# A change to a kernel

A Trainium2 kernel in raw Bass. Each change is traced through the code before it is run; then its result is given, and at the end why.

## The inputs

From the reference program:

~~~python
D_MODEL = 1024
BATCH = 1
SEQ = 256
DEPTH = 2
HEAD_DIM = 64
ROPE_THETA = 10000.0
NORM_EPS = 1e-6
N_MIXERS = 2
N_MOD = 6
A_Q_HEADS = D_MODEL // HEAD_DIM
A_KV_HEADS = A_Q_HEADS // 4
A_RADIUS = 128
B_GROUPS = ((128, 1), (512, 4), (2048, 16))
B_HEADS = D_MODEL // (2 * HEAD_DIM)
N_EXPERTS = 16
N_EXPERT_GROUPS = 4
TOP_K = 2
D_EXPERT = D_MODEL // 2
N_A_LAYERS = (DEPTH + 1) // 2
N_B_LAYERS = DEPTH // 2
kernel_name = 'hybrid_window_dilated_moe_encoder'
_drawn_inputs = setup_inputs
def setup_inputs(seed: int = 0) -> dict:
    key = jax.random.key(seed)
    ks = jax.random.split(key, 18)
    def nrm(k, shape, scale):
        return jax.random.normal(k, shape, jnp.float32) * scale
    x = nrm(ks[0], (BATCH, SEQ, D_MODEL), 1.0)
    c = nrm(ks[1], (BATCH, D_MODEL), 1.0)
    positions = jnp.arange(SEQ, dtype=jnp.int32)[None, :] + jax.random.randint(ks[2], (BATCH, 1), 0, 4096, dtype=jnp.int32)
    ada_w = nrm(ks[3], (DEPTH, D_MODEL, N_MOD * D_MODEL), 0.5 * D_MODEL ** -0.5)
    ada_b = nrm(ks[4], (DEPTH, N_MOD * D_MODEL), 0.02)
    norm_mix_g = 1.0 + nrm(ks[5], (DEPTH, D_MODEL), 0.05)
    norm_ffn_g = 1.0 + nrm(ks[6], (DEPTH, D_MODEL), 0.05)
    a_w_qkv = nrm(ks[7], (N_A_LAYERS, D_MODEL, (A_Q_HEADS + 2 * A_KV_HEADS) * HEAD_DIM), D_MODEL ** -0.5)
    a_w_o = nrm(ks[8], (N_A_LAYERS, A_Q_HEADS * HEAD_DIM, D_MODEL), (A_Q_HEADS * HEAD_DIM) ** -0.5)
    a_sink = nrm(ks[9], (N_A_LAYERS, A_Q_HEADS), 1.0)
    b_w_qkv = nrm(ks[10], (N_B_LAYERS, D_MODEL, len(B_GROUPS) * 3 * B_HEADS * HEAD_DIM), D_MODEL ** -0.5)
    b_w_o = nrm(ks[11], (N_B_LAYERS, B_HEADS * HEAD_DIM, D_MODEL), (B_HEADS * HEAD_DIM) ** -0.5)
    router_w = nrm(ks[12], (D_MODEL, N_EXPERTS), D_MODEL ** -0.5)
    router_bias = nrm(ks[13], (N_EXPERTS,), 0.01)
    exp_w_gate = nrm(ks[14], (DEPTH, N_EXPERTS, D_MODEL, D_EXPERT), D_MODEL ** -0.5)
    exp_w_up = nrm(ks[15], (DEPTH, N_EXPERTS, D_MODEL, D_EXPERT), D_MODEL ** -0.5)
    exp_w_down = nrm(ks[16], (DEPTH, N_EXPERTS, D_EXPERT, D_MODEL), D_EXPERT ** -0.5)
    final_norm_g = 1.0 + nrm(ks[17], (D_MODEL,), 0.05)
    return {'x': x, 'c': c, 'positions': positions, 'ada_w': ada_w, 'ada_b': ada_b,
            'norm_mix_g': norm_mix_g, 'norm_ffn_g': norm_ffn_g,
            'a_w_qkv': a_w_qkv, 'a_w_o': a_w_o, 'a_sink': a_sink,
            'b_w_qkv': b_w_qkv, 'b_w_o': b_w_o,
            'router_w': router_w, 'router_bias': router_bias,
            'exp_w_gate': exp_w_gate, 'exp_w_up': exp_w_up, 'exp_w_down': exp_w_down,
            'final_norm_g': final_norm_g}
def setup_inputs(seed=0):
    import zlib
    import numpy as np
    out = dict(_drawn_inputs(seed))
    spreads = {}
    factors = {'a_sink': 8.0}
    for name, (base, spread) in spreads.items():
        noise = np.random.default_rng([zlib.crc32(name.encode()), seed]).standard_normal(out[name].shape)
        drawn = base * np.exp(spread * noise) if base else spread * noise
        out[name] = __import__('jax').numpy.asarray(drawn.astype(out[name].dtype))
    for name, factor in factors.items():
        out[name] = (out[name] * factor).astype(out[name].dtype)
    return out
~~~

## The kernel

This version passes the check below. Parts that the changes do not touch are left out, as marked.

~~~python
from contextlib import ExitStack
import numpy as np
import concourse.bass as bass
from concourse import mybir
ALU = mybir.AluOpType
ACT = mybir.ActivationFunctionType
F32 = mybir.dt.float32
I32 = mybir.dt.int32
AX_X = mybir.AxisListType.X
P = 128
S, D = 256, 1024
NT = S // P
KD = D // P
# ... lines 14 to 17 left out
E, GRP = 16, 4
F = 512
KF = F // P
C = 64
PAIRS = E // 2
TOP_K = 2
X_BLOCKS = S * TOP_K // C - 1
RING = 6
SLOT = 4096
# ... lines 27 to 56 left out
def plan_loads():
# ... lines 58 to 61 left out
    order += [("moe", 0, j) for j in range(3 * E)]
# ... lines 63 to 67 left out
    order += [("moe", 1, j) for j in range(3 * E)]
    return order
ORDER = plan_loads()
LOAD = {name: n for n, name in enumerate(ORDER)}
# ... lines 72 to 90 left out
GATHERS = PAIRS + 1
# ... lines 92 to 95 left out
class Own:
    def __init__(self, eng, sem):
        self.eng, self.sem, self.n, self.turn = eng, sem, 0, 0
    def __call__(self, ins):
        self.n += 1
        ins.then_inc(self.sem, 1)
        self.eng.wait_ge(self.sem, self.turn + self.n)
def build(nc, x, c, positions, ada_w, ada_b, norm_mix_g, norm_ffn_g, a_w_qkv, a_w_o, a_sink, b_w_qkv,
          b_w_o, router_w, router_bias, exp_w_gate, exp_w_up, exp_w_down, final_norm_g, const, mask, out):
    ctx = ExitStack()
    with ctx:
        def sb(name, shape, dt=F32):
            return ctx.enter_context(nc.sbuf_tensor(name, shape, dt))
        def sem(name):
            return ctx.enter_context(nc.semaphore(name))
        ring = [sb(f"ring{s}", [P, SLOT]) for s in range(RING)]
        shared = sb("shared", [P, 3 * SLOT])
        xs = sb("xs", [P, NT, D])
# ... lines 114 to 116 left out
        gate_b = sb("gate_b", [P, D])
# ... lines 118 to 120 left out
        yxg = sb("yxg", [P, 2 * D])
        ye = yxg[:, 0:D]
        xg = yxg[:, D:2 * D].rearrange("p (k s) -> p k s", s=P)
        acc_pool = yxg[:, 0:D]
        bias_b = sb("bias_b", [P, D])
        eg = bias_b[:, 0:F]
        sg = bias_b[:, F:D]
        aT = sb("aT", [P, KF, P])
# ... lines 129 to 131 left out
        x_part = sb("x_part", [P, KD * C])
        x_xg = x_part[:, :].rearrange("p (k s) -> p k s", s=C)
# ... lines 134 to 141 left out
        rw = sb("rw", [P, KD, E])
        rbias = sb("rbias", [P, E])
# ... lines 144 to 149 left out
        sel = sb("sel", [P, NT, E])
        wgt = sb("wgt", [P, NT, E + 2])
        slot = sb("slot", [P, NT, E + 2])
        blk = sb("blk", [P, 2, 2 * X_BLOCKS + 1], I32)
        ps = ctx.enter_context(nc.psum_tensor("ps", [P, 8, 512], F32))
# ... lines 155 to 162 left out
        kT_1 = yxg[:, 0:1024].rearrange("p (c t) -> p c t", t=S)
        vv_1 = yxg[:, 1024:2048].rearrange("p (t n) -> p t n", t=NT)
        def qkv_of(layer, group):
            if layer == 0:
                return qT_all, kT_0, vv_0
            return qT_all[:, 4 * (group % 2):4 * (group % 2) + 4, :], (kT_0, kT_1)[group % 2], (vv_0, vv_1)[group % 2]
        pT = [area(6144 + 512 * b, 512) for b in range(2)]
        o_all = area(7168, 3072)
        products = area(9216, 1024)
        msk = area(10240, N_MASK)
        STEPS = B_GRPS * B_HEADS
        nm = area(11776, STEPS * NT).rearrange("p (s t) -> p s t", t=NT)
        den = area(11824, STEPS * NT).rearrange("p (s t) -> p s t", t=NT)
        esk = area(11872, A_HEADS * NT).rearrange("p (s t) -> p s t", t=NT)
        mx = area(11904, NT)
        aw = area(11906, 3 * STEPS * NT).rearrange("p (j s t) -> p j s t", j=3, t=NT)
        rt = area(0, 320).rearrange("p (j n) -> p j n", j=10)
        rr = area(320, 128).rearrange("p (j n) -> p j n", j=4)
        xb = area(448, 144).rearrange("p (j n) -> p j n", j=6)
# ... lines 182 to 187 stand in the diff
        shift_row = x_part[:, 2 * KD * E + E:2 * KD * E + 2 * E]
        oA = o_all[:, 0:2048].rearrange("p (t n) -> p t n", t=NT)
        oB = o_all.rearrange("p (g t n) -> p g t n", g=B_GRPS, t=NT)
        xnf = xn[:, :, :, :].rearrange("p t k n -> p (t k n)")
        rope1, rope2 = xnf[:, 0:512], xnf[:, 512:1024]
        sm = [area(4096, 512), area(4608, 512)]
        pr = [area(5120, 512), area(5632, 512)]
        score_bank = [ps[:, 0, :], ps[:, 1, :]]
        p_bank = [ps[:, 2, :], ps[:, 3, :]]
        o_bank = ps[:, 4, 0:NT * HD]
        qk_bank = ps[:, 5, :]
        roped_sb = [xnf[:, 1024 + 512 * b:1536 + 512 * b] for b in range(2)]
        oT = hT
        yacc = hT[:, :, :].rearrange("p k s -> p (k s)").rearrange("p (t n) -> p t n", t=NT)
        junk = area(4096, 2048).rearrange("p (t n) -> p t n", t=NT)
        xT = hT
        x_gate, x_up, x_down = (area(SLOT * j, SLOT) for j in range(3))
        ang, turns, raw, k1, k2 = (area(7168 + 64 * j, 64) for j in range(5))
        ct = area(7488, 2 * KD).rearrange("p (j k) -> p j k", j=2)
        landed = [sem(f"landed{s}") for s in range(RING)]
        s_const, s_x, s_c, s_misc, s_bias, s_out = (sem(n) for n in (
            "const_landed", "x_landed", "c_landed", "misc_landed", "gate_bias_landed", "out_stored"))
        s_mask, s_mask_again = sem("mask_landed"), sem("mask_landed_again")
        dve_step, act_step = sem("dve_step"), sem("act_step")
        c_exp, c_silu, angles, tables = sem("c_exp"), sem("c_silu"), sem("angles"), sem("rope_tables")
        ada_read, ada_read_pool, pool_step = sem("ada_read"), sem("ada_read_pool"), sem("pool_step")
        mod_out, mod_read = sem("mod_out"), sem("mod_read")
        squared, var_ready, std_ready = sem("squared"), sem("var_ready"), sem("std_ready")
        xn_ready, xn_turned = sem("xn_ready"), sem("xn_turned")
        hT_dve, hT_act = sem("hT_dve"), sem("hT_act")
        x_turned, xT_act, xT_dve, shift_summed = sem("x_turned"), sem("xT_act"), sem("xT_dve"), sem("shift_summed")
        projected, rope_read, roped = sem("projected"), sem("rope_read"), sem("roped")
        v_copied, qk_turned, qk_copied = sem("v_copied"), sem("qk_turned"), sem("qk_copied")
        scored, masked, negmax, exped = sem("scored"), sem("masked"), sem("negmax"), sem("exped")
        sink_exped, p_turned, pT_copied = sem("sink_exped"), sem("p_turned"), sem("pT_copied")
        pv_done, o_copied = sem("pv_done"), sem("o_copied")
        merge_in, merge_exped, o_ready = sem("merge_in"), sem("merge_exped"), sem("o_ready")
        o_turned, oT_dve, oT_act = sem("o_turned"), sem("oT_dve"), sem("oT_act")
        mixed, x_updated = sem("mixed"), sem("x_updated")
        rstd_ready, scaled, out_dve, out_act = sem("rstd_ready"), sem("scaled"), sem("out_dve"), sem("out_act")
        logits_scaled = sem("logits_scaled")
        logits, logits_exped, routed = sem("logits"), sem("logits_exped"), sem("routed")
        ranked, counted = sem("ranked"), sem("counted")
        picked, pw_ready, pw_turned, pwT_ready = sem("picked"), sem("pw_ready"), sem("pw_turned"), sem("pwT_ready")
        gathered, xg_ready = sem("gathered"), sem("xg_ready")
        gate_done, up_done, gate_exped, a_ready = sem("gate_done"), sem("up_done"), sem("gate_exped"), sem("a_ready")
# ... lines 234 to 240 stand in the diff
            return ring[LOAD[name] % RING]
        def arrived(eng, name):
            n = LOAD[name]
            eng.wait_ge(landed[n % RING], 16 * (n // RING + 1))
        def last_use(name):
            kind, layer = name[0], name[1]
            if kind == "ada":
                reads = [(ada_read, 12 * layer + 4 * name[2] + name[3] + 1)]
                return reads + ([(ada_read_pool, name[3] + 1)] if name[1:3] == POOL_PART else [])
            if kind == "qkv":
                return [(projected, 2 + UNITS.index((layer, name[2], 0, {2: "kv"}.get(name[2], "q") if layer == 0 else
                                                    "qkv"[name[2] % 3])))]
            if kind == "wo":
                return [(mixed, 4 * layer + 4)]
            part, pairs = name[2] % 6 // 2, PAIRS * layer + name[2] // 6 + 1
            return [((gate_done, up_done, down_done)[part], pairs * (1, 1, 2)[part])]
        def source(name):
            kind, layer = name[0], name[1]
            if kind == "ada":
                part, j = name[2], name[3]
                return ada_w[layer].rearrange("(p k) n -> p k n", k=KD)[:, 2 * j:2 * j + 2,
                                                                     2048 * part:2048 * part + 2048]
            if kind == "qkv":
                w = (a_w_qkv, b_w_qkv)[layer][0].rearrange("(p k) n -> p k n", k=KD)
                at = 512 * name[2]
                if layer == 1:
                    at = 1536 * (name[2] // 3) + 512 * (name[2] % 3)
                return w[:, :, at:at + 512]
            w = (a_w_o, b_w_o)[layer][0].rearrange("(c p) n -> p c n", p=P)
            return w[:, 4 * name[2]:4 * name[2] + 4, :]
        def expert_source(layer, e, part):
            w = (exp_w_gate, exp_w_up, exp_w_down)[part][layer][bass.ds(e, 1)]
            if part == 2:
                return w.rearrange("e (c p) n -> p (e c) n", p=P)
            return w.rearrange("e (p k) f -> p (e k) f", k=KD)
        def as_chunks(t, n):
# ... lines 277 to 282 stand in the diff
        def units_between(group):
            return {k: RUNS[1, group + 1][0][n] for k, n in BETWEEN_1.items()} if group < B_GRPS - 1 else {}
        block = ctx.enter_context(nc.Block())
        @block.sync
        def _(sp):
            def load(name):
                n = LOAD[name]
                if n >= RING:
                    for done in last_use(ORDER[n - RING]):
                        sp.wait_ge(*done)
                t = slot_of(name)
                width = {"ada": 2048, "qkv": 512, "wo": D}[name[0]]
                sp.dma_start(as_chunks(t, width), source(name)).then_inc(landed[n % RING], 16)
            def load_experts(layer):
                base = LOAD[("moe", layer, 0)]
                def one_pair(i, first):
                    for j in range(6):
                        n = base + j
                        if first:
# ... lines 302 to 307 left out
                        sp.dma_start(as_chunks(ring[n % RING], D if j // 2 == 2 else F),
                                     expert_source(layer, i * 2 + j % 2, j // 2))\
                          .then_inc(landed[n % RING], 16)
                one_pair(0, True)
                with sp.Fori(1, PAIRS) as i:
# ... lines 313 to 331 left out
        def _(act):
# ... lines 333 to 346 left out
            def gate_bias(layer, vector):
                act.dma_start(bias_b[:, :], ada_b[layer, D * vector:D * vector + D].partition_broadcast(P))\
# ... lines 349 to 379 left out
            def norm_before_ffn(layer):
                n = 2 * layer + 1
                fetch_sqrt()
                for t in range(NT):
                    act.wait_ge(x_updated, 2 * n + t - 1)
                    act.activation(junk[:, t], xs[:, t], ACT.Square, accum_out=ss[:, t:t + 1]).then_inc(squared, 1)
                    if t == 0:
                        for b in range(2):
                            act.wait_ge(x_turned, 4 * layer + b + 1)
                            act.activation(xT[:, 4 * b:4 * b + 4, 0:P], ps[:, b, :].rearrange("p (k t) -> p k t", t=P),
                                           ACT.Copy).then_inc(xT_act, 1)
                act.wait_ge(var_ready, n + 1)
                act.activation(std[:, :], ss[:, :], ACT.Sqrt).then_inc(std_ready, 1)
            def copy_v(u):
# ... lines 394 to 396 left out
                if kind == "kv":
                    act.wait_ge(rope_read, ropes_before(u) + 1)
                    src, dst = ps[:, 6 + u % 2, 256:512], vv[:, t, 0:256]
                else:
                    src, dst = ps[:, 6 + u % 2, :], vv[:, t, :]
                act.activation(dst, src, ACT.Copy).then_inc(v_copied, 1)
            def copy_qk(u):
# ... lines 404 to 407 left out
                if kind == "q":
                    first = 4 * chunk if layer == 0 else 0
                    dst = qT[:, first:first + 4, t * P:(t + 1) * P]
                else:
                    dst = kT[:, :, t * P:(t + 1) * P]
                act.activation(dst, qk_bank.rearrange("p (c t) -> p c t", t=P), ACT.Copy).then_inc(qk_copied, 1)
# ... lines 414 to 420 left out
            def copy_pT(s):
# ... lines 422 to 426 left out
                act.activation(pT[s % 2][:, 0:n], p_bank[s % 2][:, 0:n], ACT.Copy).then_inc(pT_copied, 1)
# ... lines 428 to 454 left out
            def copy_oT(layer):
                for b in (range(4) if layer == 0 else range(2)):
                    if b % 2:
                        act.wait_ge(o_turned, (0, 4)[layer] + b + 1)
                        act.activation(oT[:, 2 * b:2 * b + 2, :], ps[:, b, :].rearrange("p (c t) -> p c t", t=S),
                                       ACT.Copy).then_inc(oT_act, 1)
            def experts(layer):
                act.wait_ge(logits_scaled, layer + 1)
                act.activation(rt[:, 0], rt[:, 9], ACT.Exp, scale=-1.0).then_inc(logits_exped, 1)
                q0 = PAIRS * layer
                blocks_here = extra_block_count(act, layer)
                def pair(i, first):
                    act.wait_ge(gate_done, i + (q0 + 1))
                    act.activation(eg[:, :], ps[:, 2, :], ACT.Exp, scale=-1.0).then_inc(gate_exped, 1)
                    act.wait_ge(a_turned, i + (q0 + 1))
                    act.activation(aT[:, :, :].rearrange("p f s -> p (f s)"), ps[:, 2, :], ACT.Copy).then_inc(aT_ready, 1)
                    if not first:
                        act.wait_ge(scattered, i * 4 + 4 * q0)
                    for h in range(2):
                        act.wait_ge(down_done, i * 2 + (2 * q0 + h + 1))
                        act.activation(ye[:, 512 * h:512 * h + 512], ps[:, 4 + h, :], ACT.Copy).then_inc(y_copied, 1)
# ... lines 476 to 491 stand in the diff
                act.reg_add(blocks, blocks, 1)
            norm(0)
            rotary_tables()
            modulate(0)
            for u in RUNS[0, 0][0][:4]:
                unit(u)
            heads(RUNS[0, 0][1], BETWEEN_0, {3: lambda: copy_qk(4), 5: lambda: copy_qk(5), 9: lambda: next_gate_bias(0)})
            copy_oT(0)
            norm_before_ffn(0)
            experts(0)
            norm(2)
            gate_bias(1, 2)
            modulate(1)
            for u in RUNS[1, 0][0]:
                unit(u)
            for g in range(B_GRPS):
                heads(RUNS[1, g][1], units_between(g), {4: lambda: next_gate_bias(1)} if g == 1 else {})
            act.wait_ge(merge_in, 1)
# ... lines 510 to 513 left out
            act.wait_ge(a_turned, 2 * PAIRS)
            act.wait_ge(e_added, blocks)
# ... lines 516 to 519 left out
            act.activation(yacc[:, 1], yacc[:, 1], ACT.Copy, scale=rstd[:, 1:2]).then_inc(out_act, 1)
        @block.gpsimd
        def _(pool):
            own = Own(pool, pool_step)
            pool.wait_ge(c_silu, 1)
            for k in range(KD):
                layer, part = POOL_PART
                name = ("ada", layer, part, k // 2)
                w = as_chunks(slot_of(name), 2048)[:, k % 2, D:2 * D]
                if k % 2 == 0:
                    arrived(pool, name)
                if k == 0:
                    ins = pool.tensor_scalar(acc_pool, w, sc[:, 0:1], None, ALU.mult)
                else:
                    own(pool.tensor_scalar(products, w, sc[:, k:k + 1], None, ALU.mult))
                    ins = pool.tensor_tensor(acc_pool, acc_pool, products, ALU.add)
                if k % 2:
                    ins.then_inc(ada_read_pool, 1)
                    pool.wait_ge(ada_read_pool, k // 2 + 1)
# ... lines 539 to 545 stand in the diff
                    pool.dma_start(msk, mask).then_inc(s_mask_again, 16)
                pool.wait_ge(logits, layer + 1)
# ... lines 548 to 561 stand in the diff
            own(dve.memset(wgt[:, :, :], 0.0))
            dve.memset(slot[:, :, :], -1.0).then_inc(e_added, 1)
            def sign(ins, s, value):
                ins.then_inc(s, 1)
                dve.wait_ge(s, value)
            dve.wait_ge(c_exp, 1)
            own(dve.tensor_scalar(ct[:, 1], ct[:, 0], 1.0, None, ALU.add))
            own(dve.reciprocal(ct[:, 0], ct[:, 1]))
            sign(dve.tensor_tensor(sc[:, :], cc[:, :], ct[:, 0], ALU.mult), c_silu, 1)
            def rotary_angles():
                dve.wait_ge(s_const, 80)
                own(dve.tensor_copy(posf[:, :], posi[:, :]))
                for t in range(NT):
                    own(dve.tensor_scalar(raw[:, t * HALF:(t + 1) * HALF], cst[:, INVF:INVF + HALF], posf[:, t:t + 1], None,
                                          ALU.mult))
                for dst, lead in ((ang, 0.25), (turns, 0.0)):
                    own(dve.tensor_scalar(k1, raw, 1.0 / (2 * np.pi), lead, ALU.mult, ALU.add))
                    own(dve.tensor_scalar(k2, k1, ROUND, None, ALU.add))
                    own(dve.tensor_scalar(k1, k2, ROUND, None, ALU.subtract))
                    own(dve.scalar_tensor_tensor(dst, k1, -TWO_PI_HI, raw, ALU.mult, ALU.add))
                    own(dve.scalar_tensor_tensor(k2, k1, -TWO_PI_MID, dst, ALU.mult, ALU.add))
                    own(dve.scalar_tensor_tensor(dst, k1, -TWO_PI_LO, k2, ALU.mult, ALU.add))
                    own(dve.tensor_scalar(k2, dst, lead * 2 * np.pi, PI_SAFE, ALU.add, ALU.min))
                    dve.tensor_scalar(dst, k2, -PI_SAFE, None, ALU.max).then_inc(angles, 1)
            def ada(layer, part, k):
                name = ("ada", layer, part, k // 2)
                n = 2048 if (layer, part) != POOL_PART else D
                w = as_chunks(slot_of(name), 2048)[:, k % 2, 0:n]
# ... lines 590 to 626 left out
            def norm(n):
                dve.wait_ge(squared, 2 * n + 2)
                sign(dve.tensor_scalar(ss[:, :], ss[:, :], 1.0 / D, EPS, ALU.mult, ALU.add), var_ready, n + 1)
# ... lines 630 to 648 left out
            def rope(u):
# ... lines 650 to 670 left out
                if kind == "kv":
                    dup = roped_sb[r % 2].rearrange("p (j two d) -> p j two d", two=2, d=HD)
# ... lines 673 to 716 left out
            def mix_out(layer, side=()):
                mod(layer, 2)
                dve.tensor_tensor(rw_gain, rw[:, :, :], colm[:, layer, 2].unsqueeze(2).to_broadcast([P, KD, E]), ALU.mult)
                own(dve.tensor_tensor(rw_shift, rw[:, :, :], colm[:, layer, 3].unsqueeze(2).to_broadcast([P, KD, E]),
# ... lines 721 to 750 left out
            def route(layer):
                scores, biased, hi, lo, m1, m2, g_score, g_sel, wsel = (rt[:, j] for j in range(1, 10))
                dve.wait_ge(logits, layer + 1)
                own(dve.tensor_copy(shift_row, ps[:, 4, NT * E:NT * E + E]))
                for t in range(NT):
                    ins = dve.scalar_tensor_tensor(wsel[:, t * E:(t + 1) * E], ps[:, 4, t * E:(t + 1) * E], rstd[:, t:t + 1],
# ... lines 757 to 761 left out
                own(dve.tensor_tensor(biased.rearrange("p (t e) -> p t e", t=NT),
                                      scores.rearrange("p (t e) -> p t e", t=NT),
                                      rbias[:, :].unsqueeze(1).to_broadcast([P, NT, E]), ALU.add))
                b4 = biased.rearrange("p (g i) -> p g i", i=4)
                pair = biased.rearrange("p (m two) -> p m two", two=2)
                dve.tensor_tensor(hi[:, 0:16], pair[:, :, 0], pair[:, :, 1], ALU.max)
                own(dve.tensor_tensor(lo[:, 0:16], pair[:, :, 0], pair[:, :, 1], ALU.min))
                h2, l2 = (z[:, 0:16].rearrange("p (g two) -> p g two", two=2) for z in (hi, lo))
# ... lines 770 to 785 left out
                own(dve.tensor_tensor(wgt[:, :, 0:E], w3, m2[:, 0:NT].unsqueeze(2).to_broadcast([P, NT, E]), ALU.mult))
# ... lines 787 to 790 left out
                own(dve.scalar_tensor_tensor(slot_raw[:, :, :], ps[:, 5, 0:NT * E].rearrange("p (t e) -> p t e", t=NT), 1.0,
                                             sel[:, :, :], ALU.add, ALU.mult))
                own(dve.tensor_scalar(slot[:, :, 0:E], slot_raw[:, :, :], -1.0, None, ALU.add))
            def list_extra_blocks(layer):
                x1, x2, more, s1, s2, s3 = (xb[:, j, 8:8 + E] for j in range(6))
                tokens = ps[:, 5, NT * E:NT * E + E]
                own(dve.memset(xb[:, :, :], 0.0))
                own(dve.tensor_scalar(x1, tokens, float(C), None, ALU.is_gt))
                own(dve.scalar_tensor_tensor(x2, tokens, 2.0 * C, x1, ALU.is_gt, ALU.add))
                own(dve.scalar_tensor_tensor(more, tokens, 3.0 * C, x2, ALU.is_gt, ALU.add))
                at = 2
                for shift, to in ((1, 3), (2, 4), (4, 3), (8, 4)):
                    own(dve.tensor_tensor(xb[:, to, 8:8 + E], xb[:, at, 8:8 + E], xb[:, at, 8 - shift:8 + E - shift], ALU.add))
                    at = to
                up_to = xb[:, at, 8:8 + E].unsqueeze(1).to_broadcast([P, X_BLOCKS, E])
                number = cst[:, IOTA:IOTA + X_BLOCKS]
                past, before = (xcmp[:, j].rearrange("p (b e) -> p b e", e=E) for j in range(2))
                own(dve.tensor_tensor(past, up_to, number.unsqueeze(2).to_broadcast([P, X_BLOCKS, E]), ALU.is_le))
                own(dve.reduce_sum(xsum[:, 0], past, AX_X))
                own(dve.tensor_tensor(before, past, more.unsqueeze(1).to_broadcast([P, X_BLOCKS, E]), ALU.mult))
                own(dve.reduce_sum(xsum[:, 1], before, AX_X))
                own(dve.tensor_tensor(xsum[:, 2], number, xsum[:, 1], ALU.subtract))
                own(dve.tensor_scalar(xsum[:, 3], xsum[:, 2], 1.0, float(C), ALU.add, ALU.mult))
                own(dve.tensor_copy(blk[:, layer, 0:X_BLOCKS], xsum[:, 0]))
                own(dve.tensor_copy(blk[:, layer, X_BLOCKS:2 * X_BLOCKS], xsum[:, 3]))
                sign(dve.tensor_copy(blk[:, layer, 2 * X_BLOCKS:2 * X_BLOCKS + 1], xb[:, at, 7 + E:8 + E]), counted, layer + 1)
            def mark(out, slots, e, weight=None):
                for t in range(NT):
                    column = slot[:, t, bass.ds(e, 1)]
                    if weight is None:
                        ins = dve.tensor_scalar(out[:, t], slots, column, None, ALU.is_equal)
                    else:
                        ins = dve.tensor_scalar(out[:, t], slots, column, weight[:, t, bass.ds(e, 1)], ALU.is_equal, ALU.mult)
                return ins
            def mark_pair(out, first, weight=None):
                for b in range(2):
                    ins = mark(out[:, :, C * b:C * b + C], cst[:, IOTA:IOTA + C], first + b, weight)
                return ins
            def modulate_gather(layer, n):
# ... lines 830 to 837 left out
                ins.then_inc(xg_ready, 1)
            def add_scattered(q):
                for n in range(4):
# ... lines 841 to 843 left out
                    dve.tensor_tensor(y, y, ps[:, 6 + n % 2, :], ALU.add).then_inc(scatter_free, 1)
            def experts(layer):
                q0, g0 = PAIRS * layer, GATHERS * layer
# ... lines 847 to 849 left out
                dve.wait_ge(scatter_free, 4 * q0 + 2)
                blocks_here = extra_block_count(dve, layer)
                def pair(i, first):
                    mark_pair(pick, i * 2 + 2).then_inc(picked, 1)
                    mark_pair(pw, i * 2, wgt).then_inc(pw_ready, 1)
                    dve.wait_ge(gate_exped, i + (q0 + 1))
                    own(dve.tensor_scalar(sg[:, :], eg[:, :], 1.0, None, ALU.add))
                    own(dve.reciprocal(eg[:, :], sg[:, :]))
                    own(dve.tensor_tensor(sg[:, :], ps[:, 2, :], eg[:, :], ALU.mult))
                    dve.wait_ge(up_done, i + (q0 + 1))
                    dve.tensor_tensor(sg[:, :], ps[:, 3, :], sg[:, :], ALU.mult).then_inc(a_ready, 1)
                    if not first:
                        add_scattered(i + (q0 - 1))
                    dve.wait_ge(pw_turned, i + (q0 + 1))
                    dve.tensor_copy(pwT[:, :], ps[:, 3, 0:S]).then_inc(pwT_ready, 1)
                    modulate_gather(layer, i + (g0 + 2))
                pair(0, True)
                static = own.n
                per = 2 + 3
                with dve.Fori(1, PAIRS) as i:
# ... lines 870 to 884 stand in the diff
                    dve.wait_ge(e_dve, steps)
                e = dve.value_load(blk[0:1, layer, bass.ds(b, 1)], min_val=0, max_val=E - 1)
                start = dve.value_load(blk[0:1, layer, bass.ds(b + X_BLOCKS, 1)], min_val=C, max_val=S - C)
                slots = cst[:, bass.ds(start + IOTA, C)]
                mark(pick[:, :, 0:C], slots, e)
                for half in range(2):
                    ins = mark(pw[:, :, C * half:C * half + C], slots, e, wgt)
                ins.then_inc(e_picked, 1)
                dve.wait_ge(e_gathered, blocks)
                g3 = ps[:, 0, :].rearrange("p (k s) -> p k s", s=C)
                link(dve.tensor_tensor(x_xg[:, :, :], g3, colm[:, layer, 2].unsqueeze(2).to_broadcast([P, KD, C]), ALU.mult))
                link(dve.tensor_tensor(x_xg[:, :, :], x_xg[:, :, :],
                                       colm[:, layer, 3].unsqueeze(2).to_broadcast([P, KD, C]), ALU.add))
                dve.tensor_copy(x_pwT[:, :], ps[:, 3, 0:S]).then_inc(e_xg, 1)
                dve.wait_ge(e_exped, blocks)
                link(dve.tensor_scalar(sg[0:C, :], eg[0:C, :], 1.0, None, ALU.add))
# ... lines 901 to 906 stand in the diff
                    y = yacc[:, t, 512 * h:512 * h + 512]
                    ins = dve.tensor_tensor(y, y, ps[:, (6, 7, 0, 1)[n], :], ALU.add)
                ins.then_inc(e_added, 1)
                dve.reg_add(blocks, blocks, 1)
            def ffn_out(layer):
                own(dve.tensor_tensor(yacc[:, 0], yacc[:, 0], gate_b[:, :], ALU.mult))
                dve.tensor_tensor(xs[:, 0], xs[:, 0], yacc[:, 0], ALU.add)
                own(dve.tensor_tensor(yacc[:, 1], yacc[:, 1], gate_b[:, :], ALU.mult))
                own(dve.tensor_tensor(xs[:, 1], xs[:, 1], yacc[:, 1], ALU.add))
                q = PAIRS * (layer + 1) - 1
                for n in range(4):
                    t, h = n % 2, n // 2
                    cols = slice(512 * h, 512 * h + 512)
                    dve.wait_ge(scattered, q * 4 + n + 1)
                    y = yacc[:, t, cols]
                    own(dve.tensor_tensor(y, ps[:, 6 + n % 2, :], gate_b[:, cols], ALU.mult))
                    ins = dve.tensor_tensor(xs[:, t, cols], xs[:, t, cols], y, ALU.add)
                    if h == 0:
                        ins.then_inc(scatter_free, 1)
# ... lines 926 to 962 left out
            jobs = {step: ada_jobs(1, 1, 4 + n) for n, step in enumerate((1, 3, 4, 5))}
# ... lines 964 to 999 left out
            sign(dve.tensor_scalar(ss[:, :], ss[:, :], 1.0 / D, EPS, ALU.mult, ALU.add), var_ready, 5)
# ... lines 1001 to 1005 left out
        def _(pe):
            def mod(layer, part, piece):
# ... lines 1008 to 1014 left out
                if piece == 0:
                    at = {0: 0, 1: D, 2: 0}[part]
                    for j in range(2 if part == 0 else 1):
                        v = sums[:, at + D * j:at + D * j + D].rearrange("p (n k) -> p n k", k=KD)
                        for k in range(KD):
                            ins = pe.matmul(b[:, KD * j + k:KD * j + k + 1], v[:, :, k], ones[:, 0:1], start=True, stop=True)
                else:
                    at = {1: 0, 2: D}[part] + 512 * (piece - 1)
                    if (layer, part) == POOL_PART:
                        pe.wait_ge(ada_read_pool, 4)
                        sums, at = acc_pool, at - D
# ... lines 1026 to 1042 left out
            def router_products(t):
                for k in range(KD):
                    ins = pe.matmul(ps[:, 4, t * E:(t + 1) * E], xT[:, k, t * P:(t + 1) * P], rw_gain[:, k, :], start=k == 0,
# ... lines 1046 to 1059 left out
            def unit(u):
# ... lines 1061 to 1068 left out
                w = as_chunks(slot_of(name), 512)
# ... lines 1070 to 1139 left out
            def mix_out(layer):
# ... lines 1141 to 1155 left out
                for n in range(4):
# ... lines 1157 to 1160 left out
                    for ch in range(n_ch):
# ... lines 1162 to 1164 left out
                        ins = pe.matmul(ps[:, 4 + n, :], oT[:, ch, t * P:(t + 1) * P],
                                        as_chunks(slot_of(name), D)[:, ch % 4, 512 * h:512 * h + 512],
                                        start=ch == 0, stop=ch == n_ch - 1)
                    ins.then_inc(mixed, 1)
            def route(layer):
                pe.wait_ge(shift_summed, layer + 1)
                pe.matmul(ps[:, 4, NT * E:NT * E + E], ones, shift_sum, start=True, stop=True)
# ... lines 1172 to 1182 left out
                pe.matmul(r[:, 0:E], tri, sel[:, 0, :], start=True, stop=True)
                pe.matmul(r[:, E:2 * E], ones, sel[:, 0, :], start=True, stop=False)
                pe.matmul(r[:, E:2 * E], tri, sel[:, 1, :], start=False, stop=True)
                pe.matmul(r[:, 2 * E:3 * E], ones, sel[:, 0, :], start=True, stop=False)
                pe.matmul(r[:, 2 * E:3 * E], ones, sel[:, 1, :], start=False, stop=True).then_inc(ranked, 1)
# ... lines 1188 to 1195 left out
            def two(bank_a, bank_b, stationary, moving, chunks):
                for k in range(chunks):
                    for b, bank in enumerate((bank_a, bank_b)):
                        ins = pe.matmul(ps[C * b:C * b + C, bank, :], stationary(b, k), moving(b, k), start=k == 0,
                                        stop=k == chunks - 1)
                return ins
            def experts(layer):
                base = LOAD[("moe", layer, 0)]
                q0, g0 = PAIRS * layer, GATHERS * layer
                pe.wait_ge(picked, g0 + 1)
                gather(P)
                blocks_here = extra_block_count(pe, layer)
                def scatter(q):
                    pe.wait_ge(pwT_ready, q + 1)
                    for n in range(4):
                        t, h = n % 2, n // 2
                        pe.wait_ge(y_copied, q * 2 + (h + 1))
                        pe.wait_ge(scatter_free, q * 4 + (n + 1))
                        pe.matmul(ps[:, 6 + n % 2, :], pwT[:, t * P:(t + 1) * P], ye[:, 512 * h:512 * h + 512],
                                  start=True, stop=True).then_inc(scattered, 1)
                def pair(i, first):
                    def weights(part):
                        views = []
                        for n in (base + 2 * part, base + 2 * part + 1):
                            pe.wait_ge(landed[n % RING], i * 16 + 16 * (n // RING + 1))
                            views.append(as_chunks(ring[n % RING], D if part == 2 else F))
                        return views
                    gate_w = weights(0)
                    pe.wait_ge(xg_ready, i + (g0 + 1))
                    two(2, 2, lambda b, k: xg[:, k, C * b:C * b + C], lambda b, k: gate_w[b][:, k, :], KD)\
                        .then_inc(gate_done, 1)
                    up_w = weights(1)
                    two(3, 3, lambda b, k: xg[:, k, C * b:C * b + C], lambda b, k: up_w[b][:, k, :], KD)\
                        .then_inc(up_done, 1)
                    pe.wait_ge(picked, i + (g0 + 2))
                    gather(P)
                    if not first:
                        scatter(i + (q0 - 1))
                    pe.wait_ge(a_ready, i + (q0 + 1))
                    for f in range(KF):
                        ins = pe.transpose(ps[:, 2, f * P:(f + 1) * P], sg[:, f * P:(f + 1) * P], ident)
                    ins.then_inc(a_turned, 1)
                    pe.wait_ge(pw_ready, i + (q0 + 1))
                    for t in range(NT):
                        ins = pe.transpose(ps[:, 3, t * P:(t + 1) * P], pw[:, t, :], ident)
                    ins.then_inc(pw_turned, 1)
                    down_w = weights(2)
                    pe.wait_ge(aT_ready, i + (q0 + 1))
                    for h in range(2):
                        two(4 + h, 4 + h, lambda b, f: aT[:, f, C * b:C * b + C],
                            lambda b, f: down_w[b][:, f, 512 * h:512 * h + 512], KF).then_inc(down_done, 1)
# ... lines 1247 to 1261 stand in the diff
                    ins = pe.transpose(ps[:, 3, t * P:(t + 1) * P], pw[:, t, :], ident)
                ins.then_inc(e_gathered, 1)
                pe.wait_ge(e_landed, landings)
# ... lines 1265 to 1276 stand in the diff
                    t, h = n // 2, n % 2
                    rows = slice(C * h, C * h + C)
                    ins = pe.matmul(ps[:, (6, 7, 0, 1)[n], :], x_pwT[rows, t * P:(t + 1) * P], x_ye[rows, :],
                                    start=True, stop=True)
                ins.then_inc(e_scattered, 1)
                pe.reg_add(blocks, blocks, 1)
                pe.wait_ge(e_added, blocks)
            pe.wait_ge(s_const, 80)
            turn_xn(0)
            mod(0, 0, 0)
            pe.wait_ge(hT_dve, 4)
            pe.wait_ge(hT_act, 4)
            for u in RUNS[0, 0][0][:4]:
                unit(u)
            heads(RUNS[0, 0][1], BETWEEN_0, {2: lambda: turn(4), 4: lambda: turn(5), 5: lambda: mod(0, 1, 0),
                                             6: lambda: mod(0, 1, 1), 7: lambda: mod(0, 1, 2)})
            mix_out(0)
            route(0)
            experts(0)
# ... lines 1296 to 1312 left out
def kernel(**inputs):
# ... lines 1314 to 1321 left out
    args.append(nc.dram_tensor("out", (1, S, D), F32, kind="ExternalOutput").ap())
# ... lines 1323 to 1325 left out
~~~

## The check

Each version is built for the chip and then run in the instruction-level simulator with its race detector on. The run must end, and the outputs must be finite and agree with the reference within bounds. A version can fail by a data race, a semaphore race, a deadlock, NaN or inf, wrong values, a read of memory that it has not written, or a refusal by the build. The simulator fills memory that was never written with NaN and refuses most reads of bytes that still belong to an earlier tile.

## Change 1, to the kernel above

~~~diff
--- before.py
+++ after.py
@@ -182,6 +182,7 @@
         xcmp = area(592, 2 * X_BLOCKS * E).rearrange("p (j n) -> p j n", j=2)
         xsum = area(816, 4 * X_BLOCKS).rearrange("p (j n) -> p j n", j=4)
         slot_raw = area(848, NT * E).rearrange("p (t e) -> p t e", e=E)
+        x_aT = x_part[:, 0:KF * C].rearrange("p (f s) -> p f s", s=C)
         rw_gain = x_part[:, 0:KD * E].rearrange("p (k e) -> p k e", e=E)
         rw_shift = x_part[:, KD * E:2 * KD * E].rearrange("p (k e) -> p k e", e=E)
         shift_sum = x_part[:, 2 * KD * E:2 * KD * E + E]
@@ -234,7 +235,7 @@
         down_done, y_copied = sem("down_done"), sem("y_copied")
         a_turned, aT_ready, e_turned, e_aT = sem("a_turned"), sem("aT_ready"), sem("e_turned"), sem("e_aT")
         scattered, scatter_free = sem("scattered"), sem("scatter_free")
-        e_landed, e_picked, e_gathered, e_xg = sem("e_landed"), sem("e_picked"), sem("e_gathered"), sem("e_xg")
+        e_landed, e_landed_down, e_picked, e_gathered, e_xg = sem("e_landed"), sem("e_landed_down"), sem("e_picked"), sem("e_gathered"), sem("e_xg")
         e_up, e_exped, e_a, e_down, e_y = sem("e_up"), sem("e_exped"), sem("e_a"), sem("e_down"), sem("e_y")
         e_scattered, e_added, e_dve = sem("e_scattered"), sem("e_added"), sem("e_dve")
         def slot_of(name):
@@ -277,6 +278,12 @@
             return t[:, :].rearrange("p (k n) -> p k n", n=n)
         def rows_of(dram, q):
             return dram.rearrange("(a b c) d -> c b a d", a=S // 16, b=4, c=4)[q]
+        def extra_blocks(eng, blocks_here, i, begin, end):
+            with eng.If(i > 1):
+                with eng.If(blocks_here > i - 2):
+                    end()
+            with eng.If(blocks_here > i - 1):
+                begin()
         def extra_block_count(eng, layer):
             eng.wait_ge(counted, layer + 1)
             return eng.value_load(blk[0:1, layer, 2 * X_BLOCKS:2 * X_BLOCKS + 1], min_val=0, max_val=X_BLOCKS)
@@ -476,16 +483,17 @@
                 pair(0, True)
                 with act.Fori(1, PAIRS) as i:
                     pair(i, False)
-                    with act.If(blocks_here > i - 1):
-                        extra_block()
+                    extra_blocks(act, blocks_here, i, begin_extra, end_extra)
+                with act.If(blocks_here > PAIRS - 2):
+                    end_extra()
             blocks = act.alloc_register("act_blocks")
             act.reg_mov(blocks, 1)
-            def extra_block():
+            def begin_extra():
                 act.wait_ge(e_up, blocks)
                 act.activation(eg[0:C, :], ps[0:C, 2, :], ACT.Exp, scale=-1.0).then_inc(e_exped, 1)
                 act.wait_ge(e_turned, blocks)
-                act.activation(aT[:, :, 0:C], ps[:, 2, 0:KF * C].rearrange("p (f s) -> p f s", s=C), ACT.Copy)\
-                   .then_inc(e_aT, 1)
+                act.activation(x_aT, ps[:, 2, 0:KF * C].rearrange("p (f s) -> p f s", s=C), ACT.Copy).then_inc(e_aT, 1)
+            def end_extra():
                 act.wait_ge(e_down, blocks)
                 act.activation(x_ye[0:C, :], ps[0:C, 4, :], ACT.Copy)
                 act.activation(x_ye[C:P, :], ps[C:P, 5, :], ACT.Copy).then_inc(e_y, 1)
@@ -539,7 +547,7 @@
                 else:
                     own(ins)
             blocks = pool.alloc_register("pool_blocks")
-            pool.reg_mov(blocks, 1)
+            pool.reg_mov(blocks, 0)
             for layer in range(2):
                 if layer == 1:
                     pool.wait_ge(x_updated, 4)
@@ -548,14 +556,22 @@
                 for t in range(NT):
                     pool.memset(yacc[:, t], 0.0).then_inc(scatter_free, 1)
                 blocks_here = extra_block_count(pool, layer)
-                with pool.Fori(0, X_BLOCKS) as b:
+                def load_extra(b, first):
+                    e = pool.value_load(blk[0:1, layer, bass.ds(b, 1)], min_val=0, max_val=E - 1)
+                    if not first:
+                        pool.wait_ge(e_a, blocks)
+                        pool.reg_add(blocks, blocks, 0)
+                    for part, dst in enumerate((x_gate, x_up)):
+                        pool.dma_start(as_chunks(dst, F), expert_source(layer, e, part)).then_inc(e_landed, 16)
+                    if not first:
+                        pool.wait_ge(e_y, blocks)
+                    pool.reg_add(blocks, blocks, 1)
+                    pool.dma_start(as_chunks(x_down, D), expert_source(layer, e, 2)).then_inc(e_landed_down, 16)
+                with pool.If(blocks_here > 0):
+                    load_extra(0, True)
+                with pool.Fori(1, X_BLOCKS) as b:
                     with pool.If(blocks_here > b):
-                        pool.wait_ge(e_added, blocks)
-                        pool.reg_add(blocks, blocks, 1)
-                        e = pool.value_load(blk[0:1, layer, bass.ds(b, 1)], min_val=0, max_val=E - 1)
-                        for part, dst in enumerate((x_gate, x_up, x_down)):
-                            pool.dma_start(as_chunks(dst, D if part == 2 else F), expert_source(layer, e, part))\
-                                .then_inc(e_landed, 16)
+                        load_extra(b, False)
         @block.vector
         def _(dve):
             own = Own(dve, dve_step)
@@ -870,15 +886,16 @@
                     own.turn = (i - 1) * per
                     pair(i, False)
                     assert own.n - static == per
-                    with dve.If(blocks_here > i - 1):
-                        extra_block(layer, i - 1)
+                    extra_blocks(dve, blocks_here, i, lambda: begin_extra(layer, i - 1), end_extra)
+                with dve.If(blocks_here > PAIRS - 2):
+                    end_extra()
                 own.turn = 0
                 own.n = static + per * (PAIRS - 1)
             blocks = dve.alloc_register("dve_blocks")
             steps = dve.alloc_register("dve_steps")
             dve.reg_mov(blocks, 1)
             dve.reg_mov(steps, 0)
-            def extra_block(layer, b):
+            def begin_extra(layer, b):
                 def link(ins):
                     ins.then_inc(e_dve, 1)
                     dve.reg_add(steps, steps, 1)
@@ -901,6 +918,7 @@
                 link(dve.reciprocal(eg[0:C, :], sg[0:C, :]))
                 link(dve.tensor_tensor(sg[0:C, :], ps[0:C, 2, :], eg[0:C, :], ALU.mult))
                 dve.tensor_tensor(sg[0:C, :], ps[C:P, 3, :], sg[0:C, :], ALU.mult).then_inc(e_a, 1)
+            def end_extra():
                 dve.wait_ge(e_scattered, blocks)
                 for n in range(4):
                     t, h = n // 2, n % 2
@@ -1247,15 +1265,18 @@
                 pair(0, True)
                 with pe.Fori(1, PAIRS) as i:
                     pair(i, False)
-                    with pe.If(blocks_here > i - 1):
-                        extra_block()
+                    extra_blocks(pe, blocks_here, i, begin_extra, lambda: end_extra(layer, i))
+                with pe.If(blocks_here > PAIRS - 2):
+                    end_extra(layer, PAIRS - 1)
                 scatter(q0 + PAIRS - 1)
             blocks = pe.alloc_register("pe_blocks")
             landings = pe.alloc_register("pe_landings")
+            down_landings = pe.alloc_register("pe_down_landings")
             pe.reg_mov(blocks, 1)
-            pe.reg_mov(landings, 48)
-            def extra_block():
-                gate_w, up_w, down_w = as_chunks(x_gate, F), as_chunks(x_up, F), as_chunks(x_down, D)
+            pe.reg_mov(landings, 32)
+            pe.reg_mov(down_landings, 16)
+            def begin_extra():
+                gate_w, up_w = as_chunks(x_gate, F), as_chunks(x_up, F)
                 pe.wait_ge(e_picked, blocks)
                 gather(C)
                 for t in range(NT):
@@ -1265,12 +1286,19 @@
                 pe.wait_ge(e_xg, blocks)
                 two(2, 3, lambda b, k: x_xg[:, k, :], lambda b, k: (gate_w, up_w)[b][:, k, :], KD).then_inc(e_up, 1)
                 pe.wait_ge(e_a, blocks)
-                pe.reg_add(landings, landings, 48)
+                pe.reg_add(landings, landings, 32)
                 for f in range(KF):
                     ins = pe.transpose(ps[:, 2, f * C:(f + 1) * C], sg[0:C, f * P:(f + 1) * P], ident[0:C, 0:C])
                 ins.then_inc(e_turned, 1)
                 pe.wait_ge(e_aT, blocks)
-                two(4, 5, lambda b, f: aT[:, f, 0:C], lambda b, f: down_w[:, f, 512 * b:512 * b + 512], KF)\
+            def end_extra(layer, i):
+                down_w = as_chunks(x_down, D)
+                pe.wait_ge(y_copied, i * 2 + (2 * PAIRS * layer + 2))
+                pe.wait_ge(scatter_free, i * 4 + (4 * PAIRS * layer + 2))
+                pe.wait_ge(xg_ready, i + (GATHERS * layer + 2))
+                pe.wait_ge(e_landed_down, down_landings)
+                pe.reg_add(down_landings, down_landings, 16)
+                two(4, 5, lambda b, f: x_aT[:, f, :], lambda b, f: down_w[:, f, 512 * b:512 * b + 512], KF)\
                     .then_inc(e_down, 1)
                 pe.wait_ge(e_y, blocks)
                 for n in range(4):
~~~

### Trace

1. Diff inventory, in order.
   - `x_aT`: new view of `x_part[:, 0:256]`, shape [128, 4, 64].
   - Semaphore `e_landed_down` is added.
   - `extra_blocks`: end of block i-2, then begin of block i-1.
   - Act: `extra_block` splits at `e_down`, and its copy goes to `x_aT` instead of `aT[:, :, 0:C]`.
   - Pool: register starts at 0, and the wait on `e_added` goes. Gate and up wait on `e_a`, down waits on `e_y`, and block 0 of each layer waits on neither.
   - DVE: splits after `e_a`. The end part waits on `e_scattered` and adds to `yacc`.
   - PE: splits after `e_aT`. `landings` steps by 32 and `down_landings` by 16. The end part has four new waits and uses banks 4, 5, 6, 7, 0, 1.

2. Are begins and ends paired? `X_BLOCKS` = 256*2/64-1 = 7, and i runs 1 to 7.
   - With two blocks: i=1 begins 0. i=2 ends 0 (2 > 0) and begins 1 (2 > 1). i=3 ends 1 (2 > 1) and begins none. i=4 tests 2 > 2 and skips.
   - With seven: i=7 ends 5 and begins 6. After the loop, `blocks_here > PAIRS - 2` is 7 > 6 and ends 6.
   - With zero, nothing runs. Act, DVE and PE make the same decisions.

3. Do the `blocks` registers follow? Act, DVE and PE add 1 only in the end part, and an end always precedes the next begin. Block 0 uses 1 in both halves. PE then moves to 2 and waits `e_added` 2. The initial slot memset gave 1 and the end part gives the second. The counts agree.

4. Pool counts.
   - Layer 0, b=0: gate and up are issued, the register becomes 1, down is issued.
   - b=1: `e_a` >= 1, gate and up; `e_y` >= 1, register 2, down. b=6 waits for 6.
   - After N blocks the register is N. Layer 1's first load makes it N+1, and its b=1 waits for N+1, which is that layer's first block. `reg_add(blocks, blocks, 0)` changes nothing.

5. Can a weight load overwrite weights still being read? `e_a` follows `e_exped`, which follows `e_up`, placed on the last gate/up matmul. PE matmuls complete in program order, so both slots are free. `e_y` follows `e_down`, the last matmul reading `x_down`.

6. Does the unguarded first load need the removed wait? In layer 0 the old wait was for 1, met by the initial memset. `logits` and `counted` still precede the load, so the routing scratch in `area(0, ...)` is used under the same guard. In layer 1 Pool passes `x_updated` 4 and `logits` 2, behind all of layer 0's experts. The mask reload into `msk`, inside `x_down`, also sits behind `x_updated` 4, when every issued down load has been waited for by PE. No load crosses layers.

7. Can two loads fill one semaphore count? The Trainium skill's DMA page warns that transfers in flight on a shared semaphore can meet a wait early. `e_landed` gets 2*16 = 32 per block, and PE waits for the full 32, 64 and so on. The next pair is issued only after `e_a`, later than that wait. `e_landed_down` gets 16, and the next is issued after `e_y`, later than PE's down wait. Neither count is ambiguous.

8. PE end waits at i=1 values, layer 0, then layer 1.
   - `y_copied` 2i+2 = 4: pairs 0 and 1 gave 2 each.
   - `scatter_free` 4i+2 = 6: two memsets plus four adds in pair 1. Layer 0 finishes at 2+28, `ffn_out` adds 2 and the new memsets 2, giving 34 = 32+2, so layer 1 matches.
   - `xg_ready` i+2 = 3: one gather before the pairs plus pairs 0 and 1. `GATHERS` = 9 covers layer 1.
   - The last call passes i=7, whose pair has run. All are reachable, since Act and DVE finish `pair(i)` before their end part.

9. Banks in the end part. Banks 4 and 5 were read by Act's `ye` copies, closed by `y_copied`. Banks 6 and 7 were read by `add_scattered`, closed by `scatter_free`. Banks 0 and 1 were read by `modulate_gather`, closed by `xg_ready`. Before leaving, PE waits `e_y` and `e_added`, so a following gather or down product finds these banks read.

10. What does the next pair do to an open block? Pair i+1 reuses bank 2, but PE left begin on `e_aT`, after Act's read. Bank 3 was last read by the DVE product that raised `e_a`. DVE rewrites `pick` and `pw` after its `e_gathered` wait. Act rewrites `eg` after a `gate_done` later than PE's `e_a` wait. DVE rewrites `sg` after `gate_exped`, later than the PE transposes reading it.

11. Does `x_aT` survive until the delayed down product? `aT` would be overwritten by pair i+1, but the new bytes are in `x_part`. Act writes them after `e_turned`, later than the PE products that read `x_xg`. The next `x_xg` write is in DVE's next begin, after its end waited `e_scattered`. `rw_gain` and `shift_row` there belong to routing, between expert phases. Printed pair code never writes `x_part`.

12. `x_pwT` must now live across a pair, and its declaration and that of `x_ye` are among lines left out. Printed pair code writes `pwT`, not `x_pwT`. `x_ye` is written and read wholly inside the end part; even if it shared `x_part`, Act writes it after `e_down`. Whether `x_pwT` shares bytes with a pair buffer is not shown.

13. DVE same-engine dependence: end reads `yacc` that `add_scattered` has just written. The skill's VectorE page says DRAIN does not make this safe. Here DVE's `scatter_free` passes through PE's wait to `e_scattered` and back. Toward the next pair, `e_added`, PE, `gate_done` and `gate_exped` close the loop. Before `ffn_out`, the final-end sequence has the same adjacent `yacc` instructions as the old last block, and is reached only with seven blocks in this form. Six blocks would put an end at i=7 with the same neighbour. No printed line adds a wait there, but the new order of instructions is no tighter.

14. Is there a cycle? Gate/up of b needs `e_a` of b-1; down of b needs `e_y` of b-1, produced before begin of b. PE's end needs Act and DVE ends, which need only `e_down` and `e_scattered`. The chain is acyclic.

15. Legality: `x_aT[:, f, :]` is an SBUF stationary operand of 128 by 64, and Act copies PSUM to SBUF at equal shapes. Pool touches no PSUM. Closures are defined before the experts are called.

16. Weighing: no printed line gives a fault. The riskiest new access is the down product reading `x_aT` one pair later, closed by DVE's `e_scattered` wait before `x_xg` is rewritten. The residue is the unseen placement of `x_pwT` and the `yacc` adjacency at high block counts. The version should pass.

Verdict before the run: it passes the check (chance of passing: 87 in 100).

### Result

The version passed the check.

## Why change 1 passed

A near version failed with a data race:

~~~text
PsumBankConflict: PSUM bank conflict (core 0): Activation READ(ps) and the earlier PE WRITE(ps) both use PSUM bank 4, partitions 0-31, and nothing orders them: the earlier instruction is PE instruction #1733 and engine Activation is only synchronized with PE instructions through #1724.
Prior Instruction I-4730 :  PE Matmult out=[dt.float32@ps_set+2048:[[4096, 64], [1, 512]]] in=[dt.float32@shared_set+8192:[[12288, 128], [1, 512]], dt.float32@x_part_set:[[512, 128], [1, 64]]] start_tensor_calc=True stop_tensor_calc=False tile_size=(128, 64) tile_position=(0, 0) 
[cut]
~~~

From that version to this one:

~~~diff
--- before.py
+++ after.py
@@ -1266,7 +1266,7 @@
                 with pe.Fori(1, PAIRS) as i:
                     pair(i, False)
-                    extra_blocks(pe, blocks_here, i, begin_extra, end_extra)
+                    extra_blocks(pe, blocks_here, i, begin_extra, lambda: end_extra(layer, i))
                 with pe.If(blocks_here > PAIRS - 2):
-                    end_extra()
+                    end_extra(layer, PAIRS - 1)
                 scatter(q0 + PAIRS - 1)
             blocks = pe.alloc_register("pe_blocks")
@@ -1292,6 +1292,9 @@
                 ins.then_inc(e_turned, 1)
                 pe.wait_ge(e_aT, blocks)
-            def end_extra():
+            def end_extra(layer, i):
                 down_w = as_chunks(x_down, D)
+                pe.wait_ge(y_copied, i * 2 + (2 * PAIRS * layer + 2))
+                pe.wait_ge(scatter_free, i * 4 + (4 * PAIRS * layer + 2))
+                pe.wait_ge(xg_ready, i + (GATHERS * layer + 2))
                 pe.wait_ge(e_landed_down, down_landings)
                 pe.reg_add(down_landings, down_landings, 16)
~~~

The end part was moved behind the next `pair(i, False)`, so PE's down product of the extra block now follows that pair's own down product into banks 4 and 5 without the begin part's `e_aT` wait between them. The easiest break is there: PE writes bank 4 while Act still copies the pair's result out with `act.activation(ye[:, 512 * h:512 * h + 512], ps[:, 4 + h, :], ACT.Copy)`. The line that keeps it right is `pe.wait_ge(y_copied, i * 2 + (2 * PAIRS * layer + 2))`. Its first use is at i=2 and asks for 6, which pairs 0, 1 and 2 supply with two increments each.

The near version lacks that line. Its message names the write I-4730: output at ps_set+2048, which is 4*512 and so bank 4; moving operand at shared_set+8192, which is `x_down`; stationary operand in `x_part`, which is `x_aT`. The Activation read is likely the `ye` copy, because the other printed Act read of bank 4 waits for `e_down`. Activation was synchronized with PE only through #1724, and the write is #1733.

The `scatter_free` wait does the same for banks 6 and 7, and the `xg_ready` wait for banks 0 and 1. The message does not show these two conflicts. The rule comes from the message and from the Trainium skill's PSUM page: two engines on one bank and quadrant must be ordered.

On a chip. No chip run of this version is shown, and a pass in the simulator leaves that open.

The trace in hindsight. The forecast was right. Step 9 decided it, naming `y_copied` for banks 4 and 5; the near run confirms it for bank 4.
Step 8 is false in "PE end waits at i=1 values": `with eng.If(i > 1)` allows no end at i=1. The first is at i=2, with 6, 10 and 4; at i=7 in layer 0 they are 16, 30 and 9.
Step 13 is false in "the new order of instructions is no tighter". With six blocks, the last block formerly ran at i=6 with pair 7 after it; its end now runs at i=7 after that pair. The n=2 and n=3 adds still stand between the last `yacc[:, 0]` add and the first printed instruction of `ffn_out`.
Step 12 rested on left-out lines. The pass settles that doubt for the simulated input only.

To carry over. When the second half of a block is moved behind other work on the same engine, list every PSUM bank that half writes and find a wait for the other engine's last read of each. Then recount the wait values at the first trip that really runs the half.
